# A change to a kernel

A Trainium2 kernel in Tile. Each change is traced through the code before it is run; then its result is given, and at the end why.

## The inputs

From the reference program:

~~~python
D_MODEL = 1024
BATCH = 1
SEQ = 256
DEPTH = 1
D_CONV = D_MODEL // 2
D_POOL = D_MODEL // 2
D_SC = D_MODEL // 2
CONV_A_K = 31
SC_K = 3
POOL_WINDOWS = (2, 4, 8, 16)
N_POOL_GROUPS = len(POOL_WINDOWS)
POOL_GROUP_DIM = D_POOL // N_POOL_GROUPS
POOL_OUT_DIM = D_MODEL // N_POOL_GROUPS
MAX_WINDOW = max(POOL_WINDOWS)
N_BRANCH = 3
PROJ_SPLITS = (D_CONV, 2 * D_CONV, 2 * D_CONV + D_POOL, 2 * D_CONV + D_POOL + D_SC,
               2 * D_CONV + D_POOL + 2 * D_SC, 2 * D_CONV + D_POOL + 3 * D_SC)
D_IN_PROJ = 2 * D_CONV + D_POOL + 3 * D_SC + N_BRANCH * D_MODEL
N_MEM = 256
XATTN_HEADS = 4
XATTN_HEAD_DIM = D_MODEL // XATTN_HEADS
MOE_GROUPS = 4
EXPERTS_PER_GROUP = 4
N_EXPERTS = MOE_GROUPS * EXPERTS_PER_GROUP
EXPERT_TOP_K = 2
D_EXPERT = D_MODEL // 4
EPS = 1e-6
GRID_W = 64
ATT_HEADS = 8
ATT_KV_HEADS = 2
ATT_HEAD_DIM = 64
ATT_Q_DIM = ATT_HEADS * ATT_HEAD_DIM
ATT_KV_DIM = ATT_KV_HEADS * ATT_HEAD_DIM
ATT_BLOCK = 128
ROPE_THETA = 10000.0
X_HEADS = 4
def setup_inputs(seed=0):
    out = dict(first_inputs(seed))
    for name, value in second_inputs(seed + 1).items():
        if name != "x":
            out[name + "_2"] = value
    return out
def setup_inputs(seed=0):
    import zlib
    import numpy as np
    out = dict(_drawn_inputs(seed))
    spreads = {}
    factors = {'pool_scale': 3.448,
     'norm_x_g': 8.0,
     'norm_mem_g': 3.503,
     'b_rg': 28.109,
     'b_re': 22.265,
     'q_norm_g_2': 8.0,
     'k_norm_g_2': 6.54,
     'conv_b_2': 3.912,
     'hg_lb_2': 2.778,
     'hg_out_norm_g_2': 3.006}
    for name, (base, spread) in spreads.items():
        noise = np.random.default_rng([zlib.crc32(name.encode()), seed]).standard_normal(out[name].shape)
        drawn = base * np.exp(spread * noise) if base else spread * noise
        out[name] = jnp.asarray(drawn.astype(out[name].dtype))
    for name, factor in factors.items():
        out[name] = (out[name] * factor).astype(out[name].dtype)
    return out
~~~

## The kernel

This version passes the check below. Parts that the changes do not touch are left out, as marked.

~~~python
import copy
from contextlib import ExitStack, contextmanager
import numpy as np
import concourse.bacc as bacc
import concourse.bass as bass
import concourse.tile as tile
from concourse import mybir
from concourse.bass_utils import run_bass_kernel_spmd
F32 = mybir.dt.float32
F32R = mybir.dt.float32r
U8 = mybir.dt.uint8
AF = mybir.ActivationFunctionType
# ... lines 13 to 15 left out
P = 128
T = 256
D = 1024
EPS = 1e-6
PE = ("pe", None)
# ... lines 21 to 25 left out
def weight_plan():
# ... lines 27 to 32 left out
    def both(name, groups, turn, rows=np.arange(1024)):
        for t in range(0, 8, turn):
            for cols in groups:
                for k in range(t, t + turn, 2):
# ... lines 37 to 94 left out
VOFF = {}
# ... lines 96 to 100 left out
class Act:
    def __init__(self, hi, lo, nk):
        self.hi, self.lo, self.nk = hi, lo, nk
# ... lines 104 to 120 left out
        self.pe, self.on, self.done, self.busy = False, None, False, False
# ... lines 122 to 129 left out
class Clock:
    LAG = 0.13
    def __init__(self):
        self.free = {"pe": 0.0, "dve": 0.0, "act": 0.0, "dma": 1.7}
        self.log, self.last, self.func = {}, 0.0, None
    @staticmethod
    def span(ap):
        row = ap.ap[0][0]
        lo = ap.offset % row
        return ap.tensor.name, lo, lo + sum(s * (n - 1) for s, n in ap.ap[1:]) + 1
    def when(self, reads, writes=(), eng=None):
        t = 0.0
        for aps, every in ((reads, False), (writes, True)):
            for ap in aps:
                name, lo, hi = self.span(ap)
                for e in self.log.get(name, ()):
                    if (every or e[3]) and e[0] < hi and lo < e[1] and not e[4] == eng == "pe":
                        t = max(t, e[2] + (self.LAG + (0.12 if eng == "pe" else 0.0) if e[4] else 0.0))
        return t
    def issue(self, eng, cost, reads, writes, lag=0.0):
        end = max(self.free[eng], self.when(reads, writes, eng)) + cost
        self.free[eng] = end
        end += lag
        for ap in writes:
            name, lo, hi = self.span(ap)
            l = [e for e in self.log.get(name, ()) if not (lo <= e[0] and e[1] <= hi)]
            l.append([lo, hi, end, True, eng])
            self.log[name] = l
        for ap in reads:
            name, lo, hi = self.span(ap)
            l = self.log.setdefault(name, [])
            for e in l:
                if not e[3] and e[4] == eng and e[0] == lo and e[1] == hi:
                    e[2] = max(e[2], end)
                    break
            else:
                l.append([lo, hi, end, False, eng])
# ... lines 167 to 184 left out
                cost = 0.069 + n / 960.0 * (6.7 if name == "reciprocal" else 1.0)
                if name in ("scalar_tensor_tensor", "tensor_scalar") and any(size(x) == 1 for x in reads) and n > 1:
                    cost += 0.06
            else:
                cost = 0.093 + n / 1200.0
                f = next((x for x in args if isinstance(x, AF)), AF.Copy)
                if f not in self.BASE and f != c.func:
                    cost += 1.28
                    c.func = f
            c.issue(self.key, cost, reads, writes)
            return fn(out, *args, **kw)
        return call
class Net:
    BANKS, MORE = 4, 6
    HI, LO, STG = 4, 3, 6
    AHEAD = 1.5
    LEND, BACK = 3, 14
    MARGIN = 2.0
    def __init__(self, ctx, tc, aps, dbg=None):
        self.ctx, self.tc, self.nc, self.a = ctx, tc, tc.nc, aps
        self.dbg = dbg or {}
        self.c = Clock()
        self.V = Engine(self.c, tc.nc.vector, "dve")
        self.S = Engine(self.c, tc.nc.scalar, "act")
        self.rings = {}
        pool = lambda name, bufs, **kw: ctx.enter_context(tc.tile_pool(name=name, bufs=bufs, **kw))
        self.cpool = pool("const", 1)
        self.stg = pool("stg", self.STG)
        self.wsp = pool("wsp", 4)
        self.big = pool("big", 8)
        self.sml = pool("sml", 3)
        self.ps = pool("ps", 8, space=PSUM)
# ... lines 217 to 221 left out
        self.live, self.held = [], {}
        self.pieces, off = [], 0
        for name, _, rows, cols in PLAN:
# ... lines 225 to 231 left out
    def name(self, s):
        self.uid += 1
        return f"{s}{self.uid}"
    def tile(self, pool, shape, dt, tag, bufs):
        t = pool.tile(shape, dt, tag=tag, name=self.name(tag), bufs=bufs)
        name, ring = t.tensor.name, self.rings.setdefault((id(pool), tag), [])
        if len(ring) >= bufs:
            busy = self.busy() if tag == "b" else {x.tensor.name for x in self.kept.get(tag, {}).values()}
            old = min([x for x in ring if x not in busy] or ring, key=self.c.used)
            self.c.born(name, self.c.used(old))
            ring.remove(old)
        ring.append(name)
        return t
    @contextmanager
    def phase(self, name, **tags):
        with self.tc.tile_pool(name=name, bufs=1) as p:
            old, self.ph = getattr(self, "ph", None), (p, tags)
            yield
            self.ph = old
    def t4(self, dt=F32):
        p, tags = self.ph
# ... lines 253 to 255 left out
    def pad(self, w):
        p, tags = self.ph
        t = self.tile(p, [P, 4 * tags["padw"]], F32, "pad", tags["pad"])
        return t[:, :4 * w].rearrange("p (a t) -> p a t", a=4)
    def t8(self, dt=F32):
        return self.tile(self.big, [P, 8, T], dt, "t8", 8)
    def t1(self, w=256):
        return self.tile(self.sml, [P, 256], F32, "t1", 4)[:, :w]
    def t2(self, tag="t2", bufs=2, pool=None):
        return self.tile(pool or self.sml, [P, 2, T], F32, tag, bufs)
    def col(self, w, tag="col", bufs=8):
        return self.tile(self.sml, [P, 16 if tag == "col" else 8], F32, tag, bufs)[:, :w]
    def row(self, tag, bufs=1, pool=None):
        return self.tile(pool or self.sml, [P, T], F32, tag, bufs)
    def vec(self, name, i, n=1):
        o, _ = VOFF[name]
        return self.vecs[:, o + i:o + i + n]
    @staticmethod
    def bc(r, n):
        return r[:, None, :].to_broadcast([P, n, T])
# ... lines 276 to 278 left out
    def spawn(self, gen, prio):
        t = Task(gen, prio, self.now)
        self.tasks.append(t)
        self.tasks.sort(key=lambda x: x.prio)
        return t
# ... lines 284 to 295 left out
        at = t.at()
# ... lines 297 to 301 left out
    def wait(*ts):
        yield None, lambda: max(t.ready for t in ts) if all(t.done for t in ts) else None
    def splits(self, urgent):
        c, f = self.c, self.c.free
        for n, eng, lim, tag in ((self.n_lo, "dve", self.LO - 1, ("wlo", self.LO)),
# ... lines 307 to 312 left out
            at = max(c.when([src] + ([self.whi[n]] if eng == "dve" else [])), self.room(*tag))
# ... lines 314 to 323 left out
    def room(self, tag, bufs):
        ring = self.rings.get((id(self.wsp), tag), [])
        kept = {x.tensor.name for x in self.kept[tag].values()}
        return 0.0 if len(ring) < bufs else min((self.c.used(x) for x in ring if x not in kept), default=0.0)
    def split_weight(self, eng, n, src):
        w = src.shape[1]
        if eng == "act":
            hi = self.tile(self.wsp, [P, 1024], F32R, "whi", self.HI)[:, :w]
            self.S.copy(hi, src)
            self.whi[n] = hi
            self.n_hi += 1
        else:
            lo = self.tile(self.wsp, [P, 1024], F32R, "wlo", self.LO)[:, :w]
            self.V.tensor_sub(lo, src, self.whi[n])
            self.wlo[n] = lo
# ... lines 339 to 346 left out
    def cost(self, n):
        name, nk, nc, _ = self.pieces[n]
        return nk * nc / 1024 * (1.3 if name.startswith("w_e") else 2.7)
    def load(self, most=1 << 30):
        while self.n_dma < min(len(self.pieces), most):
            _, nk, nc, off = self.pieces[self.n_dma]
# ... lines 353 to 364 left out
    def lend(self, n):
        self.lending = True
        for _ in range(n):
            t = self.t8().rearrange("p a t -> p (a t)")
# ... lines 369 to 375 left out
        at = c.when([], [out])
# ... lines 377 to 392 left out
    def need(self, t, until=None):
# ... lines 394 to 413 left out
    def drain(self, *ts):
        for t in ts:
            self.need(t)
    def bank(self, n=1):
        def free():
            if len(self.live) + n > self.banks:
                return None
            ring, busy = self.rings.get((id(self.ps), "b"), []), self.busy()
            idle = sorted(self.c.used(x) for x in ring if x not in busy)
            k = n - 1 - (8 - len(ring))
            return 0.0 if k < 0 else idle[k] if k < len(idle) else None
        yield "pe", free
        bs = [self.bank_tile() for _ in range(n)]
        return bs[0] if n == 1 else bs
    def acquire(self, tag, n, most):
        yield None, lambda: 0.0 if self.held.get(tag, 0) + n <= most else None
        self.held[tag] = self.held.get(tag, 0) + n
# ... lines 431 to 441 left out
    def unbank(self, *bs):
        for b in bs:
            self.live.remove(b.tensor.name)
    def gtile(self):
        self.banks = self.BANKS
        room = lambda: len(self.busy()) <= 6
        while not room():
            self.need(next((g[1] for g in self.groups if g[1] is not None), self.tasks[0]), room)
        self.gowner.append(None)
        return Group(self.gbanks(2))
    def gbanks(self, n):
        self.groups.append([[], None])
        bs = []
        for _ in range(n):
# ... lines 456 to 458 left out
    def evac(self, gen, act=None, ks=(), prio=0):
        t = self.spawn(gen, prio)
# ... lines 461 to 466 left out
    def take(self, name):
        nm, nk, ncol, _ = self.pieces[self.used]
# ... lines 469 to 472 left out
        hi, lo = self.whi.pop(self.used), self.wlo.pop(self.used)
        self.used += 1
        return [(hi[:, k * ncol:(k + 1) * ncol], lo[:, k * ncol:(k + 1) * ncol]) for k in range(nk)]
# ... lines 476 to 479 left out
        at = self.c.when(aps, out)
        while at > self.now + 0.1 and self.advance():
            pass
    def mm(self, out, lhsT, rhs, start, stop):
        n = size(rhs)
        slow = rhs.dtype == F32
        self.c.issue("pe", max(0.107 if slow else 0.027, 0.0022 + n * (4 if slow else 1) / 2400.0), [lhsT, rhs], [out])
        self.nc.tensor.matmul(out, lhsT, rhs, start=start, stop=stop, skip_group_check=True)
    def transpose(self, out, in_, ident):
        self.c.issue("pe", 0.213, [in_], [out])
        self.nc.tensor.transpose(out, in_, ident)
    def lin(self, name, act, npc=4, nm=4):
        ps = self.gtile()
        nk, k = sum(self.pieces[self.used + i][1] for i in range(npc)), 0
        for _ in range(npc):
            for whi, wlo in self.take(name):
                self.block(act, k)
                self.settle((whi, wlo, act.hi[:, k], act.lo[:, k]), ps.flat)
                for m in range(nm):
                    ms = slice(m * P, (m + 1) * P)
                    self.mm(ps[:, m], whi[:, ms], act.hi[:, k], k == 0 and m % 2 == 0, False)
                    self.mm(ps[:, m], whi[:, ms], act.lo[:, k], False, False)
# ... lines 502 to 505 left out
    def lin_both(self, name, act, turn):
        pss = [self.gtile() for _ in range(2)]
        for t in range(0, 8, turn):
            for ps in pss:
                for k in range(t, t + turn, 2):
                    for i, (whi, wlo) in enumerate(self.take(name)):
                        self.block(act, k + i)
                        self.settle((whi, wlo, act.hi[:, k + i], act.lo[:, k + i]), ps.flat)
# ... lines 514 to 524 left out
        for _ in range(npc):
# ... lines 526 to 544 left out
        return Act(*[self.tile(p, [P, 2, T], F32R, "ea", 6) for _ in range(2)], nk)
# ... lines 546 to 563 left out
        self.S.activation(s, ms, AF.Abs_reciprocal_sqrt, bias=self.eps if eps is None else eps)
# ... lines 565 to 567 left out
        self.V.scalar_tensor_tensor(a, ms, eps, seed, op0=ALU.add, op1=ALU.mult)
        self.V.scalar_tensor_tensor(a, a, -0.5, seed, op0=ALU.mult, op1=ALU.mult)
        self.V.scalar_tensor_tensor(out, a, 1.5, seed, op0=ALU.add, op1=ALU.mult)
# ... lines 571 to 598 left out
    def rms(self, tiles, r, rc=None):
# ... lines 600 to 614 left out
    def memory(self, mem, gname, act, r=None, rc=None):
        m, st = self.t8(), self.Sum(self, "macc")
# ... lines 617 to 631 left out
    def k_proj(self, name, act, g, kT, rt, r):
        ps = self.lin(name, act)
        def ev():
            yield from self.wait(rt)
# ... lines 636 to 639 left out
    def v_proj(self, name, act, g, v, rt, rc):
        ps = self.lin_tok(name, act)
        def ev():
            yield from self.wait(rt)
# ... lines 644 to 649 left out
        self.V.tensor_reduce(nb, ps, axis=AX.X, op=ALU.max)
# ... lines 651 to 661 left out
    def scales(self, rt, rc, by):
        sc = [self.col(2, "scl", 4) for _ in range(2)]
        def gen():
            yield from self.wait(rt)
# ... lines 666 to 679 left out
    def xhead(self, h, q, kT, v, out, deps, vdep, sc):
        yield from self.wait(*deps)
# ... lines 682 to 703 left out
        self.unbank(b)
    def xattn(self, name, act, rt, rc, kT, v, kdep, vdep, fill):
        out = self.new_act()
        self.warm(AF.Exp)
        sct, sc = self.scales(rt, rc, 1.0 / 16)
        def ev(q, ps):
            for s in self.PAIRS:
                self.S.copy(q[:, s], ps[:, s])
                yield
        for g in range(2):
# ... lines 714 to 716 left out
            for h in (2 * g, 2 * g + 1):
                t = self.spawn(self.xhead(h, q, kT, v, out, (qd, kdep[g], sct), vdep, sc), 1)
# ... lines 719 to 721 left out
    def consts(self):
# ... lines 723 to 743 left out
        self.ident = c[:, 0:128]
# ... lines 745 to 751 left out
    def warm_up(self):
        b = self.bank_tile()
        for _ in range(self.WARM):
            self.mm(b[:, :P], self.ones1024, self.ones1024, True, True)
        self.unbank(b)
# ... lines 757 to 760 left out
    def late_consts(self):
# ... lines 762 to 765 left out
        m32 = self.t8().rearrange("p a t -> p (a t)")[:, :7 * P].rearrange("p (l t) -> p l t", l=7)
        self.dma(nc.sync, m32, a["masks"])
        nc.gpsimd.tensor_copy(self.masks, m32)
    def router_gain(self):
        yield None, lambda: self.c.when([self.wr32])
        for k in range(8):
            self.V.tensor_scalar(self.wr[:, k], self.wr32[:, k], self.vec("norm_ffn_g", k), None, op0=ALU.mult)
# ... lines 773 to 777 left out
    def mixer(self, raw, rt, r, act, keys, values):
        V, S = self.V, self.S
# ... lines 780 to 782 left out
        def a_ev(g, ps):
            yield from self.wait(rt)
# ... lines 785 to 797 left out
        conv = self.spawn(self.conv_a(apad, a_done, aact), 5)
# ... lines 799 to 802 left out
        def c_ev(g, ps):
            s = self.t2("ev", 2)
            S.copy(s, ps[:, 0:2])
# ... lines 806 to 812 left out
        def conv_c():
            for b in range(4):
                yield from self.wait(*c_done[:b // 2 + 1])
# ... lines 816 to 818 left out
                for j in (1, 2):
                    V.scalar_tensor_tensor(cc[:, b], cpad[:, b, j:j + T], wj(j), cc[:, b],
                                           op0=ALU.mult, op1=ALU.add)
                yield
        cconv = self.spawn(conv_c(), 1)
        cact = self.new_act(4)
        ps = self.lin(w, act)
        def cb_ev(ps):
            yield from self.wait(cconv)
            for g, s in enumerate(self.PAIRS):
# ... lines 829 to 832 left out
        def gates(n=2):
# ... lines 834 to 838 left out
            for _ in range(n):
# ... lines 840 to 844 left out
        merged = [self.v4() for _ in range(2)]
        mdep = [None, None]
        def c_out(g, ps):
            yield from self.wait(g2[g][1])
# ... lines 849 to 854 left out
        bands = self.t8().rearrange("p a t -> p (a t)")[:, :1536].rearrange("p (b t) -> p b t", b=4)
        self.dma(self.nc.sync, bands, self.a["bands"])
        ps = self.lin_tok(w, act)
        u = self.ph[0].tile([P, 2, 512], F32, name="u")
        def u_ev(ps):
            for i in range(2):
                S.copy(u[:, i], ps[i])
# ... lines 862 to 864 left out
        def pool_task():
            yield from self.wait(ud)
            for g in range(2):
                b = yield from self.bank()
# ... lines 869 to 875 left out
                self.unbank(b)
                yield
        pt = self.spawn(pool_task(), 1)
        g1 = gates()
        self.need(pt)
        def p_out(g, ps, dep):
            yield from self.wait(g1[g][1], dep)
            for s in self.PAIRS:
                t = self.t2()
                for i in range(2):
                    m = s.start + i
                    V.scalar_tensor_tensor(t[:, i], ps[:, m], self.vec("pool_scale", 4 * g + m),
                                           g1[g][0][:, m], op0=ALU.mult, op1=ALU.mult)
# ... lines 889 to 891 left out
        for g in range(2):
            ps = self.gtile()
            (whi, wlo), = self.take("w_pool_grp")
            for m in range(4):
                ms, k = slice(m * P, (m + 1) * P), 2 * g + m // 2
                self.mm(ps[:, m], whi[:, ms], pact.hi[:, k], m % 2 == 0, False)
                self.mm(ps[:, m], whi[:, ms], pact.lo[:, k], False, False)
# ... lines 899 to 905 left out
        def a_out(g, ps):
            yield from self.wait(g0[g][1], mdep[g])
            ts = [self.t2("ev", 2) for _ in self.PAIRS]
# ... lines 909 to 911 left out
            for j, (t, s) in enumerate(zip(ts, self.PAIRS)):
# ... lines 913 to 915 left out
            for j, t in enumerate(ts):
# ... lines 917 to 920 left out
        self.drain(*[t for t in mact.dep[4:5]])
        return mact
    def conv_a(self, apad, done, aact):
        V, S = self.V, self.S
        acc = self.v4()
        for g in range(2):
            yield from self.wait(done[g])
# ... lines 928 to 932 left out
            for j in range(1, 31):
                for b in bs:
                    V.scalar_tensor_tensor(acc[:, b], apad[:, b, j:j + T], w(b, j), acc[:, b],
                                           op0=ALU.mult, op1=ALU.add)
# ... lines 937 to 939 left out
        b = yield from self.bank()
# ... lines 941 to 946 left out
        st = self.Sum(self, "macc")
        for s in self.PAIRS:
            st.add(acc[:, s])
        yield PE
        self.mean_bc(var, st.acc, self.ones512)
# ... lines 952 to 954 left out
        self.unbank(b)
        yield
        for i in range(4):
            V.scalar_tensor_tensor(acc[:, i], acc[:, i], self.vec("ln_a_g", i), rl, op0=ALU.mult, op1=ALU.mult)
            S.activation(acc[:, i], acc[:, i], AF.Silu, bias=self.vec("ln_a_b", i))
            yield
        for g, s in enumerate(self.PAIRS):
            self.split(aact, 2 * g, 2, acc[:, s])
            yield
    def residual(self, name, act, gname, turn=0):
        nxt = self.new_act() if gname else None
        st = self.Sum(self)
        ts = []
        def ev(g, ps):
# ... lines 969 to 976 left out
            for j in range(2):
                k = 4 * g + 2 * j
                st.add(self.x[:, k:k + 2])
                yield
        both = self.lin_both(name, act, turn) if turn else None
        for g in range(2):
            ps = next(both) if turn else self.lin(name, act)
            ts.append(self.evac(ev(g, ps), nxt, range(4 * g, 4 * g + 4)))
        return nxt, st, ts
    def rms_task(self, st, after, r, rc=None, prio=0):
        def gen():
            if after is not None:
                yield from self.wait(after)
                self.warm(AF.Abs_reciprocal_sqrt)
            yield from self.rms(st.tiles, r, rc)
        return self.spawn(gen(), prio)
    def pc(self, w):
        return self.col(2 * w, "rt", 24).rearrange("p (i e) -> p i e", i=2)
    def first_max(self, src):
        V = self.V
        b4 = lambda t: t.to_broadcast([P, 2, 4])
        mx, oh, im = self.pc(1), self.pc(4), self.pc(1)
        V.tensor_reduce(mx, src, axis=AX.X, op=ALU.max)
        V.tensor_tensor(oh, src, b4(mx), op=ALU.is_ge)
        V.tensor_mul(oh, oh, self.idx4[:, None, :].to_broadcast([P, 2, 4]))
        V.tensor_reduce(im, oh, axis=AX.X, op=ALU.max)
        V.tensor_tensor(oh, oh, b4(im), op=ALU.is_equal)
        return mx, oh
    def route(self, rc, sel):
        V, S = self.V, self.S
        bank = yield from self.bank()
        lg = bank[:, 0:40].rearrange("p (i e) -> p i e", i=2)
# ... lines 1009 to 1014 stand in the diff
        for i in range(2):
            V.scalar_tensor_tensor(l[:, i], lg[:, i], rc[:, i:i + 1], self.br, op0=ALU.mult, op1=ALU.add)
        mg, ohg = self.first_max(l[:, :, 0:4])
        yield PE
        rkp = bank[:, 64:72].rearrange("p (i g) -> p i g", i=2)
        cnt = bank[:, 72:76]
        self.mm(rkp[:, 0], self.tri, ohg[:, 0], False, True)
        self.mm(rkp[:, 1], self.ones, ohg[:, 0], False, False)
        self.mm(rkp[:, 1], self.tri, ohg[:, 1], False, True)
        for i in range(2):
            self.mm(cnt, self.ones, ohg[:, i], False, i == 1)
        eg, sg = self.pc(4), self.pc(1)
# ... lines 1027 to 1030 left out
        for i in range(2):
            V.tensor_mul(pr[:, i], le[:, i], ohg[:, i, :, None].to_broadcast([P, 4, 4]))
# ... lines 1033 to 1041 left out
        V.tensor_reduce(rk, rm, axis=AX.X, op=ALU.add)
        for g in range(4):
            for i in range(2):
                V.tensor_scalar(sel[:, i, g], self.iota, rk[:, i], ohg[:, i, g:g + 1],
                                op0=ALU.is_equal, op1=ALU.mult)
# ... lines 1047 to 1049 left out
        V.tensor_reduce(cm[:, 0], cnt, axis=AX.X, op=ALU.max)
        V.tensor_copy(self.most, cm[:, 0])
        self.unbank(bank)
        V.tensor_reduce(sg, eg, axis=AX.X, op=ALU.add)
        l2 = self.pc(4)
        V.scalar_tensor_tensor(l2, oh1, -3.0e38, ls, op0=ALU.mult, op1=ALU.add)
        _, oh2 = self.first_max(l2)
        V.tensor_add(oh1, oh1, oh2)
        V.tensor_mul(ex, ex, oh1)
        V.tensor_reduce(s2, ex, axis=AX.X, op=ALU.add)
        V.tensor_mul(s2, s2, sg)
        V.reciprocal(s2, s2)
        sv = self.col(16).rearrange("p (i e) -> p i e", i=2)
# ... lines 1063 to 1074 stand in the diff
        self.V.scalar_tensor_tensor(s, h[:, T:2 * T], sc[:, 1 + e:2 + e], s, op0=ALU.mult, op1=ALU.mult)
        yield PE
        for j in range(2):
            self.transpose(h[:, j * P:(j + 1) * P], s[:, j * P:(j + 1) * P], self.ident)
        yield
# ... lines 1080 to 1087 stand in the diff
            self.mm(h, xh[:, k], wlo, False, False)
            self.mm(h, xl[:, k], whi, False, k == nk - 1)
            k += 1
        return k
    def down_mm(self, y, ea, k, whi, wlo, first, last):
        for half in range(2):
            o, cs = y[half], slice(half * 512, (half + 1) * 512)
            self.mm(o, ea[0][:, k], whi[:, cs], first, False)
            self.mm(o, ea[0][:, k], wlo[:, cs], False, False)
            self.mm(o, ea[1][:, k], whi[:, cs], False, last)
    def overflow(self, xh, xl, loads):
        V, S = self.V, self.S
        p = self.ph[0]
        ohg, rk = self.routed
        past = p.tile([P, 2, 1], F32, name="past")
# ... lines 1103 to 1112 stand in the diff
            V.tensor_sub(lo, s, hi)
            return hi, lo
        for g in range(4):
            sel = p.tile([P, 2, P], F32R, tag="osel", name=self.name("osel"))
            selT = p.tile([P, T], F32R, tag="oselT", name=self.name("oselT"))
            for i in range(2):
                V.tensor_scalar(sel[:, i], self.iota, past[:, i], ohg[:, i, g:g + 1], op0=ALU.is_equal, op1=ALU.mult)
            b = bank()
# ... lines 1121 to 1129 stand in the diff
                self.gather_split(xg[:, 0, k], xg[:, 1, k], b, k)
            y = gt().flat
            for e in range(4):
                h, k = bank(), 0
                ups, downs = loads[4 * g + e]
                for n in ups:
# ... lines 1136 to 1148 stand in the diff
                V.tensor_sub(yt[:, 1, cs], y[half], yt[:, 0, cs])
            for half in range(2):
                o = gt()
                for m in range(4):
                    for c in range(2):
                        d = (4 * half + m) * P
                        self.mm(o[:, m], yt[:, c, d:d + P], selT, c == 0 and m % 2 == 0, c == 1)
                for s in self.PAIRS:
                    k = slice(4 * half + s.start, 4 * half + s.stop)
                    V.tensor_add(self.x[:, k], self.x[:, k], o[:, s])
    def gather(self, out, xh, xl, sel, k):
        for n, (xp, i) in enumerate([(xp, i) for i in range(2) for xp in (xh, xl)]):
            self.mm(out, xp[:, i, k * P:(k + 1) * P], sel[:, i], n == 0, n == 3)
    def gather_split(self, hi, lo, ps, k):
        g = self.vec("norm_ffn_g", k)
        self.S.activation(hi, ps, AF.Copy, scale=g)
        self.V.scalar_tensor_tensor(lo, ps, g, hi, op0=ALU.mult, op1=ALU.subtract)
    def moe(self, st, xdone, fill):
        V, S = self.V, self.S
        p = self.ph[0]
        rc = self.col(2, "rc", 2)
        rt = self.rms_task(st, xdone[1], None, rc)
        xh, xl = [self.t8(F32R).rearrange("p a t -> p (a t)").rearrange("p (i d) -> p i d", i=2) for _ in range(2)]
        sel = p.tile([P, 2, 4, P], F32R, name="sel")
        sc = p.tile([P, 4, 8], F32, name="sc")
        self.most = p.tile([P, 1], mybir.dt.int32, name="most")
        def xtok():
            for half in range(2):
                yield from self.wait(xdone[half])
                for i in range(2):
                    b = yield from self.bank()
                    for j in range(4):
                        self.transpose(b[:, j * P:(j + 1) * P], self.x[:, half * 4 + j, i * P:(i + 1) * P], self.ident)
                    yield
                    cs = slice(half * 512, half * 512 + 512)
                    S.copy(xh[:, i, cs], b)
                    V.tensor_sub(xl[:, i, cs], b, xh[:, i, cs])
                    self.unbank(b)
                    yield
        def routing():
# ... lines 1189 to 1194 stand in the diff
        while self.tasks:
            self.need(self.tasks[0])
        of = lambda nm, e: [i for i, x in enumerate(PLAN) if x[:2] == (nm, e)]
        loads = [(of("w_e_gu", e), of("w_e_down", e)) for e in range(16)]
        ET = mybir.EngineType
        most = self.nc.values_load(self.most[0:1, 0:1], engines=[ET.PE, ET.Activation, ET.DVE, ET.SP],
                                   min_val=0, max_val=T)
        clock = copy.deepcopy(self.c.__dict__)
        with self.phase("ovf"):
            with self.tc.If(most > P):
                self.overflow(xh, xl, loads)
# ... lines 1206 to 1243 stand in the diff
            gs = slice(g * P, (g + 1) * P)
            (h,), k = self.gbanks(1), 0
            for _ in range(4):
                for wb in self.take("w_e_gu"):
                    self.settle(wb + (xgh[:, k, gs], xgl[:, k, gs]), [h])
                    k = self.up_mm(h, xgh[:, :, gs], xgl[:, :, gs], [wb], k)
                    self.run()
            ea = self.new_ea()
            t = self.groups[-1][1] = self.spawn(self.expert_hidden(h, sc[:, g], e % 4, ea), 0)
            return ea, t
        def combine(g, y, after):
            yt = self.t8(F32R).rearrange("p a t -> p (a t)").rearrange("p (c d) -> p c d", c=2)
            for j in range(2):
                cs = slice(j * 512, j * 512 + 512)
                S.copy(yt[:, 0, cs], y[j])
                V.tensor_sub(yt[:, 1, cs], y[j], yt[:, 0, cs])
                yield
            for m in range(8):
                if m % 4 == 0:
                    yield "pe", lambda: 0.0 if after is None else after.ready if after.done else None
                for c in range(2):
                    self.mm(dn[m // 2][:, m % 2], yt[:, c, m * P:(m + 1) * P], selT[:, g],
# ... lines 1266 to 1268 left out
        for e in range(16):
            (ea, t), nxt = nxt, hidden(e + 1) if e < 15 else None
            if e == self.BACK:
# ... lines 1272 to 1277 left out
            for k in range(2):
                (whi, wlo), = self.take("w_e_down")
                self.settle((whi, wlo, ea[0][:, k], ea[1][:, k]), y)
                self.down_mm(y, ea, k, whi, wlo, e % 4 == 0 and k == 0, e % 4 == 3 and k == 1)
                self.run()
            if e % 4 == 3:
                last = own[1] = self.spawn(combine(e // 4, y, last), 0)
# ... lines 1285 to 1287 left out
    def block1(self):
        x = self.x
        self.dma(self.nc.sync, self.vecs, self.a["vecs"])
        for i, (k, n) in enumerate(((0, 2), (2, 2), (4, 4))):
# ... lines 1292 to 1294 left out
        raw, act, st, r = self.new_act(), self.new_act(), self.Sum(self), self.row("r", 2)
        def parts():
            for k in range(0, 8, 2):
# ... lines 1298 to 1300 left out
                st.add(x[:, k:k + 2])
                yield
        def start():
            yield from self.wait(rt)
            late = None
            for k in range(0, 8, 2):
                h = self.t2()
                for i in range(2):
                    self.V.scalar_tensor_tensor(h[:, i], x[:, k + i], self.vec("norm_mix_g", k + i), r,
                                                op0=ALU.mult, op1=ALU.mult)
# ... lines 1311 to 1316 left out
        pt = self.spawn(parts(), 1)
        raw.dep = [pt] * 8
        rt = self.rms_task(st, pt, r, None, 1)
        act.dep = [self.spawn(start(), 1)] * 8
        rm, rmc = self.row("rm"), self.col(2, "rmc", 1)
        vd, kd, mt, tl = [], [], [], []
        def keys(load):
# ... lines 1324 to 1328 left out
            self.spawn(self.router_gain(), 9)
            tl.extend((self.t8(), self.t8().rearrange("p a t -> p (a t)").rearrange("p (i d) -> p i d", i=2)))
# ... lines 1331 to 1336 left out
        act, st, xd = self.residual("w_o", mact, "norm_x_g", 4)
        rc = self.col(2, "rc", 2)
        rt = self.rms_task(st, xd[1], None, rc)
        self.show("x1", x)
        with self.phase("xattn", t4=2):
            o = self.xattn("w_xq", act, rt, rc, tl[1], tl[2], kd, vd, values)
            self.drain(*o.dep)
# ... lines 1344 to 1346 left out
        _, st, xd = self.residual("w_xo", o, None)
        self.show("x2", x)
        self.kT2 = self.t8()
        def fill2():
            self.kd2 = [self.k_proj("w_xkv_2", mem2, g, self.kT2, self.mt2[1], self.rm2) for g in range(2)]
        with self.phase("moe"):
            dn = self.moe(st, xd, fill2)
        return dn
    def between(self, dn):
        V, x = self.V, self.x
# ... lines 1357 to 1359 left out
        st, sg = self.Sum(self), self.Sum(self, "macc")
        r, rc, rf = self.row("r", 2), self.col(2, "rc", 2), self.row("rl")
        def first():
# ... lines 1363 to 1369 left out
            for j in range(4):
                k = 2 * j
                st.add(x[:, k:k + 2])
# ... lines 1373 to 1375 left out
            b, c = bs = yield from self.bank(2)
            self.mean_bc(b[:, :T], st.acc, self.ones1024)
            self.mean_bc(c[:, :T], sg.acc, self.ones1024)
            yield
            def mix(o, w):
                m = self.small(w)
                V.tensor_scalar(m, b[:, o:o + w], EPS, None, op0=ALU.mult)
# ... lines 1383 to 1385 left out
            self.mean_col(b[:, T:T + 2], st.acc)
# ... lines 1387 to 1391 left out
        def second():
            yield from self.wait(t)
# ... lines 1394 to 1397 left out
            self.unbank(*bs)
        def scale():
            yield from self.wait(t2)
            for k in range(8):
                V.scalar_tensor_tensor(x[:, k], x[:, k], self.vec("norm_f_g", k), rf, op0=ALU.mult, op1=ALU.mult)
                yield
        t = self.spawn(first(), 0)
        t2 = self.spawn(second(), 1)
        act.dep = [t] * 8
        self.xt = self.spawn(scale(), 8)
        return act, t, t2, r, rc
    def mixer2(self, act, rt, rct, r, rc):
        V, S = self.V, self.S
# ... lines 1411 to 1416 left out
        def bounds():
# ... lines 1418 to 1424 left out
            V.tensor_scalar(lbm, lb, -1.0, 1.0, op0=ALU.mult, op1=ALU.add)
            yield
        bt = self.spawn(bounds(), 3)
        p = self.ph[0]
        w = "w_in_2"
        f, kk, qq = [self.t8().rearrange("p (d a) t -> p d a t", d=2) for _ in range(3)]
# ... lines 1431 to 1434 left out
        def f_ev(d, ps):
            yield from self.wait(rt, bt)
# ... lines 1437 to 1440 left out
            for b in range(4):
                V.tensor_scalar(f[:, d, b], f[:, d, b], lbm[:, d, b:b + 1], lb[:, d, b:b + 1],
                                op0=ALU.mult, op1=ALU.add)
# ... lines 1444 to 1452 left out
        def a_ev(ps):
            for s in self.PAIRS:
                S.copy(qa[:, s], ps[:, s])
# ... lines 1456 to 1460 left out
        def k_ev(ps):
            yield from self.wait(rt)
# ... lines 1463 to 1467 left out
        heads = self.spawn(self.gqa(qa, ka, vt, deps, sqs, rct, rc), 2)
        deps["f"] = [self.evac(f_ev(d, self.lin(w, act))) for d in range(2)]
        deps["q"] = self.evac(mul_r(q, self.lin(w, act), AF.Silu))
        deps["hg"] = hg = self.spawn(self.hgrn(f, kk, qq, q, vt, sg, deps), 1)
        def v_ev(g, ps):
            yield from self.wait(rct)
# ... lines 1474 to 1478 left out
        def g_ev(ps):
            yield from self.wait(deps["k"])
# ... lines 1481 to 1498 left out
    def gqa(self, qa, ka, vt, deps, sqs, rt, rc):
        V, S = self.V, self.S
        rq, rk = self.v4(), self.row("rk", 1, self.ph[0])[:, None]
        self.pairs, self.mact = [], None
        def pair(b):
            yield from self.acquire("prob", 2, 4)
            bs = yield from self.bank(2)
            sc = [x.rearrange("p (a t) -> p a t", a=2) for x in bs]
            probs = []
            for j in range(2):
                rows = slice(64 * j, 64 * j + 64)
                for i in range(2):
                    self.mm(sc[j][:, i], rq[rows, b, i * P:(i + 1) * P], rk[rows, 0], i == 0, True)
            yield
            for j in range(2):
                p = yield from self.softmax(sc[j], *[t[:, :, b, j] for t in qs])
                probs.append(p)
                self.unbank(bs[j])
                yield
            yield None, lambda: 0.0 if len(deps["v"]) == 2 else None
            yield from self.wait(*deps["v"])
# ... lines 1520 to 1526 left out
            ob = yield from self.bank()
# ... lines 1528 to 1534 left out
            S.copy(qa[:, b], o)
            self.unbank(ob)
            yield None, lambda: None if self.mact is None else 0.0
            mact = self.mact
            S.copy(mact.hi[:, b], qa[:, b])
            V.tensor_sub(mact.lo[:, b], qa[:, b], mact.hi[:, b])
            mact.mark(b)
        yield from self.wait(deps["a"], rt)
        b = yield from self.bank()
# ... lines 1544 to 1548 left out
        qs = [self.col(16).rearrange("p (i b j) -> p i b j", i=2, b=4) for _ in range(2)]
        fl = [t.rearrange("p i b j -> p i (b j)") for t in qs]
        rb = rc[:, :, None].to_broadcast([P, 2, 8])
# ... lines 1552 to 1570 left out
        yield from self.wait(deps["k"])
# ... lines 1572 to 1586 left out
    def hgrn(self, f, kk, qq, q, vt, sg, deps):
        V, S = self.V, self.S
        flat = lambda t: t.rearrange("p a t -> p (a t)")
        yield from self.wait(*deps["f"], deps["q"])
# ... lines 1591 to 1593 left out
        at = self.t8().rearrange("p (i n) t -> p i n t", i=2)
# ... lines 1595 to 1685 left out
        yield from self.wait(*deps["v"], self.sgd)
        self.tails = [self.spawn(tail(n), 1) for n in (0, 2)]
    def squared(self, st, y, banks, gname):
        V, S = self.V, self.S
# ... lines 1690 to 1701 left out
    def lin_post(self, name, act, gname, gnext, fill=None, col=False, together=False):
        y, st = self.t8(), self.Sum(self, "macc")
# ... lines 1704 to 1708 left out
    def post(self, y, st, after, gnext, fill=None, col=False):
        V, x = self.V, self.x
# ... lines 1711 to 1715 left out
        def fin():
            yield from self.wait(rt, after)
# ... lines 1718 to 1763 left out
    def ffn(self, act, rt, r):
        V, S = self.V, self.S
        def hidden(i, ps, ea):
            yield from self.wait(rt)
# ... lines 1768 to 1786 left out
        def group(i):
            ps = self.lin("w_up_2", act)
            ea = self.new_act(2)
# ... lines 1790 to 1793 left out
        for i in range(0, 22, 2):
            if i < 18:
                ahead.append(group(i + 4))
            ea = ahead.pop(0)
# ... lines 1798 to 1801 left out
        y, st = self.t8(), self.Sum(self, "macc")
# ... lines 1803 to 1806 left out
    def block2(self, dn, out):
# ... lines 1808 to 1822 left out
        with self.phase("xattn2", t4=2):
            o = self.xattn("w_xq_2", act, rt, rc, self.kT2, v, self.kd2, vd, fill)
            self.drain(*o.dep)
        act, rt, r = self.lin_post("w_xo_2", o, "post_x_g_2", "pre_ffn_g_2")
        self.show("x6", self.x)
        with self.phase("ffn", t4=2, pad=2, padw=258):
            y, st, t = self.ffn(act, rt, r)
# ... lines 1830 to 1910 left out
~~~

## The check

Each version is built for the chip and then run in the instruction-level simulator with its race detector on. The run must end, and the outputs must be finite and agree with the reference within bounds. A version can fail by a data race, a semaphore race, a deadlock, NaN or inf, wrong values, a read of memory that it has not written, or a refusal by the build. The simulator fills memory that was never written with NaN and refuses most reads of bytes that still belong to an earlier tile. Tile gives a tile its slot at its first write; tiles of one tag take their slots in the order in which the code first writes them, while other ready work may be reordered; a deadlock over slots is found when the kernel is built.

## Change 1, to the kernel above

~~~diff
--- before.py
+++ after.py
@@ -1009,6 +1009,8 @@
         for k in range(8):
             for i in range(2):
                 self.mm(lg[:, i], self.x[:, k, i * P:(i + 1) * P], self.wr[:, k], i == 0 and k == 0, k == 7)
+            if k % 2 and k < 7:
+                yield PE
         l = self.t1(40).rearrange("p (i e) -> p i e", i=2)
         b4 = lambda t: t.to_broadcast([P, 2, 4])
         yield
@@ -1063,12 +1065,14 @@
         V.tensor_copy(sv[:, :, 0:1], rc[:, :, None])
         V.tensor_mul(sv[:, :, 1:5], ex, b4(s2))
         self.sv = sv
-    def slot_scalars(self, out, bank, sel, g):
-        o = bank[:, g * 8:g * 8 + 5]
-        for i in range(2):
-            self.mm(o, sel[:, i].bitcast(F32), self.sv[:, i, 0:5], i == 0 and g == 0, i == 1)
-        self.V.tensor_copy(out, o)
-        self.V.tensor_scalar(out[:, 1:5], out[:, 1:5], out[:, 0:1], None, op0=ALU.mult)
+    def slot_scalars(self, out, bank, sels):
+        n = len(sels)
+        b = bank[:, :8 * n].rearrange("p (g e) -> p g e", g=n)[:, :, 0:5]
+        for g, sel in enumerate(sels):
+            for i in range(2):
+                self.mm(b[:, g], sel[:, i].bitcast(F32), self.sv[:, i, 0:5], i == 0 and g == 0, i == 1)
+        self.V.tensor_copy(out[:, :, 0:5], b)
+        self.V.tensor_mul(out[:, :, 1:5], out[:, :, 1:5], out[:, :, 0:1].to_broadcast([P, n, 4]))
     def expert_hidden(self, h, sc, e, ea):
         s = self.tile(self.ph[0], [P, T], F32, "hs", 2)
         self.S.activation(s, h[:, 0:T], AF.Silu, scale=sc[:, 0:1])
@@ -1080,8 +1084,8 @@
         hv = h[:, :T].rearrange("p (j t) -> p j t", j=2)
         self.S.copy(ea[0], hv)
         self.V.tensor_sub(ea[1], hv, ea[0])
-    def new_ea(self):
-        return [self.tile(self.ph[0], [P, 2, P], F32R, "mea", 4) for _ in range(2)]
+    def new_ea(self, bufs=4):
+        return [self.tile(self.ph[0], [P, 2, P], F32R, "mea", bufs) for _ in range(2)]
     def up_mm(self, h, xh, xl, wb, k, nk=8):
         for whi, wlo in wb:
             self.mm(h, xh[:, k], whi, k == 0, False)
@@ -1103,10 +1107,11 @@
         V.tensor_scalar(past, rk, float(-P), None, op0=ALU.add)
         bank = lambda: self.ps.tile([P, 512], F32, tag="b", name=self.name("b_"))
         gt = lambda: Group([bank() for _ in range(2)])
+        wide = lambda dt: self.big.tile([P, 8, T], dt, tag="t8", name=self.name("o"), bufs=8)
         def load(n):
-            s = p.tile([P, 1024], F32, tag="ost", name=self.name("ost"))
-            hi = p.tile([P, 1024], F32R, tag="ohi", name=self.name("ohi"))
-            lo = p.tile([P, 1024], F32R, tag="olo", name=self.name("olo"))
+            s = wide(F32).rearrange("p a t -> p (a t)")[:, :1024]
+            hl = wide(F32R).rearrange("p a t -> p (a t)")
+            hi, lo = hl[:, :1024], hl[:, 1024:]
             off = self.pieces[n][3]
             self.nc.sync.dma_start(s, self.a["wstream"][off:off + P * 1024].rearrange("(p w) -> p w", p=P))
             S.copy(hi, s)
@@ -1121,9 +1126,10 @@
             for i in range(2):
                 self.transpose(b[:, i * P:(i + 1) * P], sel[:, i].bitcast(F32), self.ident)
             S.copy(selT, b[:, :T])
-            sc = p.tile([P, 8], F32, tag="osc", name=self.name("osc"))[:, 0:5]
-            self.slot_scalars(sc, bank(), sel, 0)
-            xg = p.tile([P, 2, 8, P], F32R, tag="oxg", name=self.name("oxg"))
+            sc = p.tile([P, 1, 8], F32, tag="osc", name=self.name("osc"))
+            self.slot_scalars(sc, bank(), [sel])
+            sc = sc[:, 0, 0:5]
+            xg = wide(F32R).rearrange("p a t -> p (a t)").rearrange("p (c k t) -> p c k t", c=2, k=8)
             for k in range(8):
                 b = bank()[:, :P]
                 self.gather(b, xh, xl, sel, k)
@@ -1136,13 +1142,13 @@
                     hi, lo = load(n)
                     k = self.up_mm(h, xg[:, 0], xg[:, 1], [(hi[:, c * 512:(c + 1) * 512], lo[:, c * 512:(c + 1) * 512])
                                                            for c in range(2)], k)
-                ea = self.new_ea()
+                ea = self.new_ea(2)
                 for _ in self.expert_hidden(h, sc, e, ea):
                     pass
                 for k in range(2):
                     hi, lo = load(downs[k])
                     self.down_mm(y, ea, k, hi, lo, e == 0 and k == 0, e == 3 and k == 1)
-            yt = p.tile([P, 2, 1024], F32R, tag="oy", name=self.name("oy"))
+            yt = wide(F32R).rearrange("p a t -> p (a t)").rearrange("p (c d) -> p c d", c=2)
             for half in range(2):
                 cs = slice(half * 512, half * 512 + 512)
                 S.copy(yt[:, 0, cs], y[half])
@@ -1189,6 +1195,33 @@
             yield from self.wait(rt)
             yield from self.route(rc, sel)
         xt, ro = self.spawn(xtok(), 1), self.spawn(routing(), 0)
+        selT = p.tile([P, 4, T], F32R, name="selT")
+        xgh, xgl = [p.tile([P, 8, 4 * P], F32R, name=n) for n in ("xgh", "xgl")]
+        def scalars():
+            yield from self.wait(ro)
+            b = yield from self.bank()
+            self.slot_scalars(sc, b, [sel[:, :, g] for g in range(4)])
+            self.unbank(b)
+        def selt():
+            yield from self.wait(ro)
+            for j in range(2):
+                b = yield from self.bank()
+                for g in range(2):
+                    for i in range(2):
+                        self.transpose(b[:, g * T + i * P:g * T + (i + 1) * P], sel[:, i, 2 * j + g].bitcast(F32),
+                                       self.ident)
+                yield
+                S.copy(selT[:, 2 * j:2 * j + 2], b.rearrange("p (g t) -> p g t", g=2))
+                self.unbank(b)
+        def gathers(k):
+            yield from self.wait(ro, xt)
+            b = yield from self.bank()
+            self.gather(b, xh, xl, sel.rearrange("p i g s -> p i (g s)"), k)
+            yield
+            self.gather_split(xgh[:, k], xgl[:, k], b, k)
+            self.unbank(b)
+        gd = [self.spawn(gathers(k), 1) for k in range(8)]
+        sct, sT = self.spawn(scalars(), 2), self.spawn(selt(), 3)
         self.warm(AF.Exp)
         fill()
         self.drain(ro, xt)
@@ -1206,38 +1239,10 @@
         self.c.__dict__.update(clock)
         self.lend(self.LEND)
         with self.phase("moe1"):
-            return self.experts(xh, xl, sel, sc)
-    def experts(self, xh, xl, sel, sc):
+            return self.experts(xgh, xgl, sc, selT)
+    def experts(self, xgh, xgl, sc, selT):
         V, S = self.V, self.S
-        p = self.ph[0]
-        selT = p.tile([P, 4, T], F32R, name="selT")
-        xgh, xgl = [p.tile([P, 8, 4 * P], F32R, name=n) for n in ("xgh", "xgl")]
-        def scalars():
-            b = yield from self.bank()
-            for g in range(4):
-                self.slot_scalars(sc[:, g, 0:5], b, sel[:, :, g], g)
-            self.unbank(b)
-        def selt():
-            for j in range(2):
-                b = yield from self.bank()
-                for g in range(2):
-                    for i in range(2):
-                        self.transpose(b[:, g * T + i * P:g * T + (i + 1) * P], sel[:, i, 2 * j + g].bitcast(F32),
-                                       self.ident)
-                yield
-                S.copy(selT[:, 2 * j:2 * j + 2], b.rearrange("p (g t) -> p g t", g=2))
-                self.unbank(b)
-        def gathers(k):
-            b = yield from self.bank()
-            self.gather(b, xh, xl, sel.rearrange("p i g s -> p i (g s)"), k)
-            yield
-            self.gather_split(xgh[:, k], xgl[:, k], b, k)
-            self.unbank(b)
-        gd = [self.spawn(gathers(k), 1) for k in range(8)]
-        sct = self.spawn(scalars(), 2)
-        sT = self.spawn(selt(), 3)
         self.warm(AF.Silu)
-        self.drain(*gd, sct, sT)
         dn = [self.bank_now().rearrange("p (a t) -> p a t", a=2) for _ in range(4)]
         def hidden(e):
             g = e // 4
~~~

### Trace

1. The hunks, in order.
   - `route`: `yield PE` after k = 1, 3, 5, inside the `lg` accumulation in the held bank.
   - `slot_scalars`: takes a list of selectors, up to four column groups of 8 in one bank, with one PSUM copy and one broadcast multiply.
   - `new_ea`: gains a `bufs` argument. `overflow` passes 2.
   - `overflow`: `wide` takes tiles from `self.big`, tag `t8`, for staging, hi/lo, `xg` and `yt`. `sc` becomes `[P, 1, 8]`.
   - `moe`: `selT`, `xgh`, `xgl` and the tasks `scalars`, `selt`, `gathers` now come before `fill()` and before the `If`.
   - `experts`: these items and the drain leave, and the signature changes.

2. `route`. Does a pause in the accumulation let another matmul clear its bits? The only start is `i == 0 and k == 0`. It clears the whole 2 KiB bank, so `lg[:, 1]` at k = 0 overwrites, and k = 1 to 7 add. After k = 1 the task yields with `bank` still in `self.live`, since `self.unbank(bank)` comes much later. Other tasks get banks by `self.bank()`, which counts only idle ones. The Trainium skill's PSUM page puts the clearing region of a starting matmul in its own bank only, so starts elsewhere do no harm. `self.x` is only read by `xtok` meanwhile, and `overflow`, which writes it, comes after all tasks. Closed.

3. `slot_scalars` with n = 4. `bank[:, :32]` viewed as `(g e)` gives groups at columns 0, 8, 16, 24, of which 5 each are used. Matmuls: g = 0, i = 0 starts; g = 0, i = 1 adds; g = 1, i = 0 has no start and finds clear bits, so it overwrites; g = 3, i = 1 adds last. The copy reads exactly the 20 written columns into `out[:, :, 0:5]`. The multiply takes `out[:, :, 1:5]` and column 0 broadcast to `[P, 4, 4]`. It writes columns 1 to 4 and never column 0, so the broadcast source is intact. Both inputs start in the same partition of SBUF. The value is the same product as the former `tensor_scalar`. Columns 5 to 7 of `sc` stay unwritten, but `expert_hidden` reads `sc[:, 0:1]` and `sc[:, 1 + e:2 + e]`, at most column 4. With n = 1, the shapes are `[P, 1, 5]` and `[P, 1, 4]`, and `sc[:, 0, 0:5]` restores the two-dimensional view.

4. Who writes what the early tasks read? `self.sv` is set on the last line of `route`. `scalars` runs only after `wait(ro)`, so the attribute exists and its columns are written. `sel` is filled in `route` for g = 0 to 3, i = 0 to 1. `gathers` waits for both `ro` and `xt`, so all of `xh` and `xl` is written. For k = 0 it reads `xh[:, i, 0:128]`, for k = 7 columns 896 to 1023. `xgh[:, k]` is 512 wide, one bank, which matches. `selt` fills `selT[:, 0:2]` and then `[:, 2:4]`; each bank gets four transposes of 128 columns, 512 in all.

5. Is anything unfinished when `experts` starts, now that its drain is gone? `while self.tasks: self.need(self.tasks[0])` stands before the `If`, and all ten tasks are in `self.tasks` by then. A gather holds one bank across one yield and then releases it; none holds a bank while asking for another. The `bank` limit and `gtile`'s `len(self.busy()) <= 6` therefore always get relief. The clock copy is taken after the loop, so restoring it keeps the finished tasks' times.

6. Slots of `t8` in `overflow`: is there a circular wait? Tiles in first-write order for g = 0: `xg`, then `s`, `hl` for each load, then `yt`. Smallest demand: `xg` + `s` + `hl` = 3. With three free slots, load 0 takes the last two. `s` of load 1 takes the slot of `s` of load 0 after its copy and subtraction. `hl` of load 1 waits for `up_mm` of load 0, which is earlier code. Middle trips repeat this. After the last `down_mm`, `yt` takes a free slot. For g = 1, `xg` comes beside `yt`, and `s`, `hl` wait at worst for the matmuls that read `yt`, earlier again. No cycle arises with three.

7. Are there three free? Live across the `If`: `xh`, `xl`, `self.kT2`, and `mem2`, which `k_proj` reads as an `Act` with hi and lo. If those are two tiles of this tag, as `Act.hi` and `Act.lo` suggest, the sum is 5, so 8 - 5 = 3 are free. `new_act` is left out, so its pool cannot be confirmed. The former attention tiles `tl[1]`, `tl[2]` have had their last reads. Could `self.x` also be one? Its allocation is not printed. `LEND = 3` fits the same count. No circular wait is shown.

8. Shapes of `wide`: `[P, 8, 256]` is 2048 columns. `s` uses 1024; `hl` gives two halves of 1024; `xg` is 2 × 8 × 128 = 2048; `yt` is 2 × 1024. Each part read is written first: `s` by DMA, `hi` by `S.copy`, `lo` by `tensor_sub`, `xg` by `gather_split` for all k. The F32R type in this tag already occurs in `xh`. `wide` bypasses `self.rings`, which for this tag only feed the time estimate; the real slots belong to the pool, so later `lend` tiles are still ordered after these.

9. `new_ea(2)`. Two tiles, hi and lo, are live. The next expert's hi is first written after this expert's `down_mm` calls in the code, so its slot is released by earlier PE work. No wait turns back on itself.

10. Space. Old peak inside the `moe` phase: `selT` 4 + `xgh` 16 + `xgl` 16 + `hs` 2 + `mea` 4 = 42 KiB, beside `sel`. New with `ovf`: 36 KiB in `moe`, plus `osel` 1, `oselT` 1, `hs` 2, `mea` 2 = 6 KiB, plus `osc` and `past` at 32 bytes each. That is 64 bytes above the former 42 KiB peak. With `moe1` it is 42 KiB. The total with constants cannot be formed, since their allocations are left out. The remaining risk is a margin below 64 bytes in exactly this phase.

11. Does moving the last read of `xh` and `xl` into the `If` lose a dependency? `overflow` reads them through `self.gather`, and later `t8` tiles reuse their slots. Their releases depend on all accessors, the conditional ones included, and Tile emits the waits. `overflow` writes none of `xgh`, `xgl`, `sc`, `selT`; its own names are local. `combine` uses `selT`, and `hidden` uses `xgh` and `xgl`, which `experts` receives as arguments. Whether an unprinted line in `experts` still names `p` cannot be seen.

12. Weighing. Selection, accumulation and early gathers all have their writers before their readers. The riskiest new access is `wide`'s demand on the shared `t8` slots, closed by the count 2 + 1 + 2 = 5 of 8 and a smallest demand of 3, though part of that count rests on unprinted allocations. Next is the 64-byte growth. No certain fault was found, so the forecast is that the version passes.

Verdict before the run: it passes the check (chance of passing: 85 in 100).

### Result

The version deadlocked.

~~~text
DeadlockException: Deadlock detected!
Tile o584_4161 (needed by I-4144, BassTileConditionalBlock from kernel.py::1237) is waiting for a slot of tag 't8' of pool 'big' (bufs=8); only 3 of that tag's slots are held (by t8505_3650, t8507_3655, t8508_3656), but this control-flow block can't start until as many are free as its body uses.
If the tiles on a line above must be live at the same time, raise bufs= for their tag or give some of them another tag.
  line 1911, in kernel: with tile.TileContext(nc) as tc:
~~~

## Trying a fix

The block at line 1237 is `with self.tc.If(most > P):`; it waits for as many `t8` slots as its body uses. By creation order the three holders are likely `self.kT2`, `xh` and `xl`. The body reads `xh` and `xl`, so they cannot leave first, and `kT2` serves the next block: five slots are free. Each `wide` call in `overflow` makes a new tile. Per group that is `xg`, `yt` and, with four `ups` and two `downs`, 4 × 6 × 2 for `load`: 50, or 200 over four groups. That presumably spreads over all eight. Step 6 counted tile by tile with a demand of three, but the block claims its slots beforehand. A repair must bound the body's tiles by five: four tiles made once and rewritten, without the space the old tags took.

~~~diff
--- before.py
+++ after.py
@@ -1108,9 +1108,10 @@
         bank = lambda: self.ps.tile([P, 512], F32, tag="b", name=self.name("b_"))
         gt = lambda: Group([bank() for _ in range(2)])
-        wide = lambda dt: self.big.tile([P, 8, T], dt, tag="t8", name=self.name("o"), bufs=8)
+        wide = lambda dt: self.big.tile([P, 8, T], dt, tag="t8", name=self.name("o"), bufs=8).rearrange("p a t -> p (a t)")
+        xg = wide(F32R).rearrange("p (c k t) -> p c k t", c=2, k=8)
+        ost, hl = wide(F32), wide(F32R)
+        yt = wide(F32R).rearrange("p (c d) -> p c d", c=2)
         def load(n):
-            s = wide(F32).rearrange("p a t -> p (a t)")[:, :1024]
-            hl = wide(F32R).rearrange("p a t -> p (a t)")
-            hi, lo = hl[:, :1024], hl[:, 1024:]
+            s, hi, lo = ost[:, :1024], hl[:, :1024], hl[:, 1024:]
             off = self.pieces[n][3]
             self.nc.sync.dma_start(s, self.a["wstream"][off:off + P * 1024].rearrange("(p w) -> p w", p=P))
@@ -1130,5 +1131,4 @@
             self.slot_scalars(sc, bank(), [sel])
             sc = sc[:, 0, 0:5]
-            xg = wide(F32R).rearrange("p a t -> p (a t)").rearrange("p (c k t) -> p c k t", c=2, k=8)
             for k in range(8):
                 b = bank()[:, :P]
@@ -1149,5 +1149,4 @@
                     hi, lo = load(downs[k])
                     self.down_mm(y, ea, k, hi, lo, e == 0 and k == 0, e == 3 and k == 1)
-            yt = wide(F32R).rearrange("p a t -> p (a t)").rearrange("p (c d) -> p c d", c=2)
             for half in range(2):
                 cs = slice(half * 512, half * 512 + 512)
~~~

The body now makes four `t8` tiles in all, so beside the three holders seven of eight slots are taken and the block can start. Each rewrite waits for the earlier reads of the same bytes, all earlier in the code, in the same order as the former single-slot tags gave. Space is unchanged from the failing version. The remaining risk is a second fault behind this one, in a later slot wait or the early gathers; passing is likely. Chance of passing: 87 in 100.

The patched version passed the check.

The run confirms that a body with four `t8` tiles can start; it does not show that the old demand was all eight, nor does it name the holders, which the try called likely. With three of eight slots held, the refusal means that the old body made at least six `t8` tiles of its own. Nor does the run show that tiles had to be made once: the message also offers another tag, which would take space. The patched version was not run on a chip. The patch cures the fault for the check and keeps the early gathers and the shared slots. It gives up rotation: every `load` rewrites one `ost` and one `hl`.

## Why change 1 failed

The rule comes from the message: a control-flow block cannot start until as many slots of a tag are free as its body uses, beside those that tiles the body uses already hold. Here the likely holder `self.kT2`, which code after the block still reads, cannot be released first, so the wait never ends. In the passing kernel the SBUF scratch of `overflow` came from `p`, the pool of phase `ovf`, where no tile from outside the block held slots.

On a chip. The build stops while the instructions are being ordered, so no program exists and nothing reaches a chip.

The trace in hindsight. Step 6 went wrong: "Smallest demand: `xg` + `s` + `hl` = 3." It rotated the slots tile by tile, as in straight-line code, and took a start with three free for enough. The block is scheduled as one unit and needs its slots at entry. The printed code showed the clash: `wide` asks for a ring of 8 with many tiles, while `self.kT2`, a tile of that ring, is written before the block and read after it.

Step 7 counted five live tiles, two of them for `mem2`; the message shows three. Its remark that `LEND = 3` fits that count gave no support. Step 12 closed the riskiest access on these two counts. The 64-byte growth of step 10 did not stop the patched version, which passed.

To carry over. When tiles made inside a `tc.If` body move to a tag shared with tiles live across the block, compare the slots that the whole body uses with those free at its entry or already held by tiles that the body uses. A tile of that tag written before the block that code after it still reads stays held, where that code cannot be scheduled ahead of the block, and cannot supply a slot.
